# Two-layer model with Fourier, pooling, Hyena and attention mixers, and feed-forward parts

A Trainium2 kernel in raw Bass, and a series of changes to it. Each change is traced through the code, then its result is given.

`build` records each instruction as a token on one of five queues, for PE, DVE, ACT, Pool and SP; `put` adds a wait on every token in `after` and, unless `chain=False`, on the queue's previous token. An instruction increments its semaphore only if some token waits for it, while each DMA always adds 16. Weight chunks stream through three slots of `WS` and, unless raw, are split into high and low F32R parts in two slots of `WH` and `WL`, so that `prod` needs three matmuls per term. Working tensors are placed by byte offset in a zone from `ZO`, and no allocator orders the reuse of those bytes; the waits must. For the eight PSUM banks, `free` holds a token at or behind the last reader of each and `take` hands it to the next writer.

## The inputs

The reference program's inputs, by name, type and shape:

~~~text
x: float32 [1, 512, 1024]
c: float32 [1, 1024]
ctx: float32 [1, 256, 1024]
c_ctx: float32 [1024]
w_mod: float32 [1, 1024, 6144]
b_mod: float32 [1, 6144]
norm1_g: float32 [1, 1024]
norm2_g: float32 [1, 1024]
w_in: float32 [1, 1024, 6144]
pool_w: float32 [1, 4, 64, 64]
pool_scale: float32 [1, 256]
hyena_conv_w: float32 [1, 3, 768]
hyena_conv_b: float32 [1, 768]
hyena_filt_w1: float32 [1, 33, 64]
hyena_filt_b1: float32 [1, 64]
hyena_filt_w2: float32 [1, 64, 64]
hyena_filt_b2: float32 [1, 64]
hyena_filt_w3: float32 [1, 64, 1024]
hyena_filt_b3: float32 [1, 1024]
hyena_freq: float32 [1, 64]
hyena_skip: float32 [1, 2, 256]
na_rpb: float32 [1, 4, 15, 31]
w_branch: float32 [1, 4, 256, 1024]
w_out: float32 [1, 1024, 1024]
ffn_w_up: float32 [1, 1024, 5632]
ffn_conv_w: float32 [1, 3, 2816]
ffn_conv_b: float32 [1, 2816]
ffn_w_down: float32 [1, 2816, 1024]
final_norm_g: float32 [1024]
meta_tokens_2: float32 [16, 1024]
attn_norm_2: float32 [1, 1024]
ffn_norm_2: float32 [1, 1024]
final_norm_2: float32 [1024]
fox_w_in_2: float32 [1, 1024, 4112]
fox_b_f_2: float32 [1, 16]
fox_q_norm_2: float32 [1, 64]
fox_k_norm_2: float32 [1, 64]
fox_w_out_2: float32 [1, 1024, 1024]
hgrn_w_in_2: float32 [0, 1024, 4096]
hgrn_lower_bounds_2: float32 [1, 1024]
hgrn_g_norm_2: float32 [0, 128]
hgrn_w_out_2: float32 [0, 1024, 1024]
ffn_w_in_2: float32 [1, 1024, 5632]
ffn_w_out_2: float32 [1, 2816, 1024]
~~~

## The kernel

This version passes the check below. Parts that the changes do not touch are left out, as marked.

~~~python
import math
import numpy as np
import concourse.bass as bass
from concourse import mybir
from concourse.alu_op_type import AluOpType as ALU
F32 = mybir.dt.float32
F32R = mybir.dt.float32r
ACT = mybir.ActivationFunctionType
AX = mybir.AxisListType
L = 512
NT = 528
D = 1024
EPS = 1e-6
PHASES = []
NPE = [0]
TWO_PI = 2.0 * math.pi
C1 = 6.28125
C2 = 0.0019350051879882812
C3 = TWO_PI - C1 - C2
MAGIC = 12582912.0
VEC = [("b_mod", 48), ("norm1_g", 8), ("norm2_g", 8), ("pool_scale", 2), ("conv_w", 18), ("conv_b", 6),
       ("skip", 4), ("fconv_w", 66), ("fconv_b", 22), ("final_g", 8), ("attn_g", 8), ("ffn_g", 8),
       ("final2_g", 8), ("cc", 16), ("q_g", 1), ("k_g", 1), ("f_b1", 1), ("f_b2", 1), ("f_freq", 1),
       ("fox_b", 1)]
VOFF = {}
NV = 0
# ... lines 27 to 30 left out
    def __init__(self, fn, waits, sem, amount):
        self.fn, self.waits, self.sem, self.amount = fn, waits, sem, amount
        self.used = False
        self.value = 0
class Queue:
    def __init__(self, sem):
        self.sem, self.items, self.last = sem, [], None
    def put(self, fn, after=(), chain=True, sem=None, amount=1):
        waits = [t for t in after if t is not None]
        if chain and self.last is not None:
            waits.append(self.last)
        for t in waits:
            t.used = True
        tok = Tok(fn, waits, sem or self.sem, amount)
        self.items.append(tok)
        self.last = tok
        return tok
    def count(self, totals):
        for t in self.items:
            if t.used or t.amount == 16:
                totals[id(t.sem)] = totals.get(id(t.sem), 0) + t.amount
                t.value = totals[id(t.sem)]
# ... lines 53 to 65 left out
def build(nc, A, out):
    U8 = 1024
    base = (nc.sbuf_base + 31) // 32 * 32
    def sbt(name, shape, dt, off):
        return nc.alloc_sbuf_tensor_at(name, shape, dt, offset=base + off)
    PS = nc.alloc_psum_tensor("PS", [128, 4096], F32)
    def bank(b, n=512, p0=0, p1=128, off=0):
        return PS[p0:p1, b * 512 + off:b * 512 + off + n]
    def sem(name):
        return nc.alloc_semaphore(name)
    PE, V, S, G, SP = (Queue(sem(n)) for n in ("s_pe", "s_dve", "s_act", "s_pool", "s_sp"))
    def mm(o, l, r, start, stop, after=()):
        NPE[0] += 2 if l.dtype == F32 else 1
        return PE.put(lambda e: e.matmul(o, l, r, start=start, stop=stop), after, chain=False)
    def tr(o, i, ident, after=()):
        NPE[0] += 1
        return PE.put(lambda e: e.transpose(o, i, ident), after, chain=False)
    def act(o, i, f, after=(), bias=None, scale=1.0, accum=None):
        kw = {} if bias is None else {"bias": bias}
        if accum is not None:
            kw["accum_out"] = accum
        return S.put(lambda e: e.activation(o, i, f, scale=scale, **kw), after)
    def tt(o, a, b, op, after=(), q=None):
        return (q or V).put(lambda e: e.tensor_tensor(o, a, b, op), after)
    def ts(o, a, s1, s2, op0, op1=None, after=(), q=None):
        if op1 is None:
            return (q or V).put(lambda e: e.tensor_scalar(o, a, s1, None, op0), after)
        return (q or V).put(lambda e: e.tensor_scalar(o, a, s1, s2, op0, op1), after)
    def stt(o, a, s, b, op0, op1, after=()):
        return V.put(lambda e: e.scalar_tensor_tensor(o, a, s, b, op0, op1), after)
    def cp(o, a, after=(), q=None):
        return (q or V).put(lambda e: e.tensor_copy(o, a), after)
    def rcp(o, a, after=()):
        return V.put(lambda e: e.reciprocal(o, a), after)
    def rmax(o, a, after=(), negate=False):
        return V.put(lambda e: e.tensor_reduce(o, a, AX.X, ALU.max, negate=negate), after)
    def memset(q, o, v, after=()):
        return q.put(lambda e: e.memset(o, v), after)
    nload = [0]
    def load(dst, src, after=(), q=None):
        nload[0] += 1
        s = sem(f"ld{nload[0]}")
        return (q or SP).put(lambda e: e.dma_start(dst, src), after, chain=False, sem=s, amount=16)
    VT = sbt("VT", [128, NV], F32, 0)
    ID = sbt("ID", [128, 128], F32, 1024 + 128)
    ONE = sbt("ONE", [128, 128], F32, 1664)
    MASK = sbt("MASK", [128, 128], F32, 2176)
    MODT = sbt("MODT", [128, 96], F32, 2688)
    SM = sbt("SM", [128, 256], F32, 3072)
    CACT = sbt("CACT", [128, 16], F32, 4096)
    CTMP = sbt("CTMP", [128, 16], F32, 4160)
    RST = sbt("RST", [128, 528], F32, 4224)
    FIX = 6400
    assert NV * 4 <= 1152
    WS = sbt("WS", [128, 3, 2048], F32, FIX)
    WH = sbt("WH", [128, 2, 2048], F32R, FIX + 24 * U8)
    WL = sbt("WL", [128, 2, 2048], F32R, FIX + 40 * U8)
    XO = FIX + 56 * U8
    XH = sbt("XH", [128, 8, NT], F32R, XO)
    XL = sbt("XL", [128, 8, NT], F32R, XO + 16896)
    SQ = sbt("SQ", [128, 8, NT], F32, XO + 16896)
    ZO = XO + 33792
    HH = sbt("HH", [128, 22, L], F32R, ZO)
    HL = sbt("HL", [128, 22, L], F32R, ZO + 45056)
    X = sbt("X", [128, 8, L], F32, ZO + 90112)
    TO = ZO + 90112 + 16384
    T = [sbt(f"T{i}", [128, L], F32, TO + 2048 * i) for i in range(3)]
    assert base + TO + 3 * 2048 <= nc.sbuf_usable_end, (base + TO + 6144, nc.sbuf_usable_end)
    def vec(name, i=0, p0=0, p1=128):
        c = VOFF[name] + i
        return VT[p0:p1, c:c + 1]
    A1, AC, A2, AF, QG, MOD1 = 0, 8, 16, 24, 32, 40
    t_vec = load(VT[:, :], A["vecs"])
    t_id = load(ID[:, :], A["ident"])
    t_mask = load(MASK[:, :], A["causal"])
    t_one = memset(G, ONE[:, :], 1.0)
    w_in = A["w_in"].rearrange("(k p) n -> p k n", p=128)
    w_mod = A["w_mod"].rearrange("(k p) n -> p k n", p=128)
    w_br = A["w_branch"].rearrange("(k p) n -> p k n", p=128)
    w_out = A["w_out"].rearrange("(k p) n -> p k n", p=128)
# ... lines 146 to 149 left out
    u_in = A["ffn_w_in"].rearrange("(k p) n -> p k n", p=128)
    u_out = A["ffn_w_out"].rearrange("(k p) n -> p k n", p=128)
    chunks = []
    def cols(w, c, n, raw=False, k0=0, k1=8):
        chunks.append((raw, k1 - k0, n, [(0, w[:, k0:k1, c:c + n])]))
    for i in range(8):
        cols(w_mod, 256 * i, 256, raw=True)
    for i in range(8):
        cols(w_in, 256 * i, 256)
    for dd in range(4):
        for b in range(4):
            cols(w_in, 2048 + b * 1024 + dd * 256, 256)
            cols(w_mod, 256 * (8 + 4 * dd + b), 256, raw=True)
        cols(w_br, dd * 256, 256)
    for i in range(4):
        cols(w_out, 256 * i, 256)
    for f in range(22):
        chunks.append((False, 8, 256, [(0, w_up[:, :, 128 * f:128 * f + 128]),
                                       (128, w_up[:, :, 2816 + 128 * f:2816 + 128 * f + 128])]))
    for m in range(8):
        for h in range(2):
            cols(w_dn, 128 * m, 128, k0=11 * h, k1=11 * h + 11)
    for i in range(16):
        cols(f_in, 256 * i, 256)
    cols(f_in, 4096, 16)
    for i in range(4):
        cols(f_out, 256 * i, 256)
    for f in range(22):
        chunks.append((False, 8, 256, [(0, u_in[:, :, 128 * f:128 * f + 128]),
                                       (128, u_in[:, :, 2816 + 128 * f:2816 + 128 * f + 128])]))
    for m in range(8):
        for h in range(2):
            cols(u_out, 128 * m, 128, k0=11 * h, k1=11 * h + 11)
    s_ws = [[sem(f"s_ws{i}_{j}") for j in range(2)] for i in range(3)]
    class Stream:
        def __init__(self):
            self.at = -1
            self.loaded = 0
            self.split = 0
            self.landed = {}
            self.left = {}
            self.conv = {}
            self.nconv = 0
            self.done = {}
            self.place = {}
        def loads(self):
            while self.loaded < len(chunks):
                j = self.loaded
                if j >= 3 and j - 3 not in self.left:
                    return
                raw, nk, n, parts = chunks[j]
                after = self.left[j - 3] if j >= 3 else []
                view = WS[:, j % 3, 0:nk * n].rearrange("p (k n) -> p k n", k=nk)
                toks = []
                for x, (c, src) in enumerate(parts):
                    w = src.shape[2]
                    dst = view[:, :, c:c + w]
                    toks.append(SP.put(lambda e, dst=dst, src=src: e.dma_start(dst, src), after, chain=False,
                                       sem=s_ws[j % 3][x], amount=16))
                self.landed[j] = toks
                self.loaded += 1
        def convert(self, j):
            raw, nk, n, parts = chunks[j]
            if raw or j in self.conv:
                return
            q = self.nconv
            self.place[j] = q % 2
            old = self.done.get(q - 2)
            size = nk * n
            src = WS[:, j % 3, 0:size]
            h = act(WH[:, q % 2, 0:size], src, ACT.Copy, after=[*self.landed[j], old])
            lo = tt(WL[:, q % 2, 0:size], src, WH[:, q % 2, 0:size].bitcast(F32), ALU.subtract, after=[h, old])
            self.conv[j] = (h, lo, q)
            self.left[j] = [h, lo]
            self.nconv += 1
        def next(self):
            if self.at >= 0:
                if self.at in self.conv:
                    self.done[self.conv[self.at][2]] = PE.last
                elif self.at not in self.left:
                    self.left[self.at] = [PE.last]
            self.at += 1
            j = self.at
            self.loads()
            self.convert(j)
            if j + 1 < len(chunks):
                if j + 1 in self.landed:
                    self.convert(j + 1)
            self.loads()
            raw, nk, n, parts = chunks[j]
            if raw:
                v = WS[:, j % 3, 0:nk * n].rearrange("p (k n) -> p k n", k=nk)
                return v, None, self.landed[j]
            s = self.place[j]
            vh = WH[:, s, 0:nk * n].rearrange("p (k n) -> p k n", k=nk)
            vl = WL[:, s, 0:nk * n].rearrange("p (k n) -> p k n", k=nk)
            return vh, vl, [self.conv[j][0], self.conv[j][1]]
    W = Stream()
    free = {b: [] for b in range(8)}
    t_rst = [None]
    ring = [0]
    def take(b):
        r = free[b]
        free[b] = []
        return r
    def nextbank(banks=(0, 1, 2)):
        ring[0] += 1
        return banks[ring[0] % len(banks)]
    def prod(o, terms, after=(), first=True, last=True):
        n = len(terms)
        for i, (lh, ll, rh, rl) in enumerate(terms):
            t = mm(o, lh, rh, first and i == 0, False, after if i == 0 else ())
            t = mm(o, lh, rl, False, False)
            t = mm(o, ll, rh, False, last and i == n - 1)
        return t
    def prod32(o, terms, after=()):
        n = len(terms)
        for i, (l, r) in enumerate(terms):
            t = mm(o, l, r, i == 0, i == n - 1, after if i == 0 else ())
        return t
    def split(hi, lo, full, after=()):
        h = act(hi, full, ACT.Copy, after=after)
        l = tt(lo, full, hi.bitcast(F32), ALU.subtract, after=[h, *after])
        return [h, l]
    def rms_stats(sq, after, src, n, c0, stat, ready=()):
        blocks = [(x, min(128, n - x)) for x in range(0, n, 128)]
        nb, w = len(blocks), blocks[0][1]
        fr = [t for i in range(nb) for t in take(3 + i)]
        for k in range(8):
            s = act(sq[:, k, c0:c0 + n], src(k), ACT.Square, after=[*after[k], *(ready if k == 0 else ())])
            for i, (x, w) in enumerate(blocks):
                t = mm(bank(3 + i, 1, p1=w), sq[:, k, c0 + x:c0 + x + w], ONE[:, 0:1], k == 0, k == 7,
                       [s, t_one, *fr] if i == 0 else ())
        sums = PS[0:w, 1536:1536 + 512 * nb].rearrange("p (i c) -> p i c", c=512)[:, :, 0]
        s = act(stat[0:w, 0:nb], sums, ACT.Sqrt, after=[t, t_eps], bias=SM[0:w, 255:256], scale=1.0 / D)
        for i in range(nb):
            free[3 + i] = [s]
        r = rcp(stat[0:w, 0:nb], stat[0:w, 0:nb], after=[s])
        b = 3
        fr = take(b)
        for i, (x, w) in enumerate(blocks):
            v = ts(RST[0:w, x:x + w], ID[0:w, 0:w], stat[0:w, i:i + 1], None, ALU.mult, after=[t_id, t_rst[0]])
            t = mm(bank(b, w, off=x), ONE[0:w, :], RST[0:w, x:x + w], True, True, [v, *fr])
        t_rst[0] = t
        return b, t
    def rms_apply(st, src, n, c0, scales, shifts, dst, sq, ready=(), full=False):
        b, t = st
        toks = []
        late = None
        for k in range(8):
            cell = dst(k) if full else sq[:, k, c0:c0 + n]
            v = stt(cell, src(k), scales(k), bank(b, n), ALU.mult, ALU.mult, after=[t, *ready])
            if full:
                toks.append([v])
                continue
            hi, lo = dst(k)
            if shifts is None:
                h = act(hi, cell, ACT.Copy, after=[v, *ready])
                now = lambda hi=hi, lo=lo, h=h, cell=cell: toks.append(
                    [h, tt(lo, cell, hi.bitcast(F32), ALU.subtract, after=[h])])
            else:
                h = act(hi, cell, ACT.Identity, after=[v, *ready], bias=shifts(k))
                now = lambda hi=hi, lo=lo, h=h, cell=cell, k=k: toks.append(
                    [h, stt(lo, cell, shifts(k), hi.bitcast(F32), ALU.add, ALU.subtract, after=[h])])
            if late:
                late()
            late = now
        free[b] = [v]
        if late:
            late()
        return toks
    def prodk(outs, terms_of, after, ready_k):
        for k in range(8):
            for x, o in enumerate(outs):
                lh, ll, rh, rl = terms_of[x][k]
                w = [*after, *ready_k[k]] if x == 0 else ()
                mm(o, lh, rh, k == 0, False, w)
                mm(o, lh, rl, False, False)
                t = mm(o, ll, rh, False, k == 7)
        return t
    t_eps = memset(G, SM[:, 255:256], EPS)
    def mark(name):
        PHASES.append((name, NPE[0]))
    cc0 = VOFF["cc"]
    s = act(CACT[:, :], VT[:, cc0:cc0 + 16], ACT.Silu, after=[t_vec])
    t_cact = s
    CA = CACT[:, :].rearrange("p (j k) -> p j k", j=2)
    MT = MODT[:, :].rearrange("p (m j) -> p m j", j=2)
    MODB = 7
    t_mod = {}
    def modchunk(i):
        w, _, ready = W.next()
        fr = take(MODB)
        for m in range(2):
            for k in range(8):
                t = mm(bank(MODB, 2, off=2 * (2 * i + m)), w[:, k, 128 * m:128 * m + 128], CA[:, :, k],
                       k == 0, k == 7, [*ready, t_cact, *fr] if k == 0 else ())
        for m in range(2):
            mb = 2 * i + m
            v = ts(MODT[:, 2 * mb:2 * mb + 2], bank(MODB, 2, off=2 * mb), vec("b_mod", mb), None, ALU.add,
                   after=[t, t_vec])
            t_mod[mb] = v
        free[MODB] = [v]
    MACC = sbt("MACC", [128, 256], F32, ZO + 111 * U8)
    def modchunk_v(i):
        w, _, ready = W.next()
        for k in range(8):
            if k == 0:
                v = ts(MACC[:, :], w[:, k, :], CACT[:, k:k + 1], None, ALU.mult, after=[*ready, t_cact, *t_macc])
            else:
                v = stt(MACC[:, :], w[:, k, :], CACT[:, k:k + 1], MACC[:, :], ALU.mult, ALU.add)
        W.left[W.at] = [v]
        def rest():
            fr = take(MODB)
            for m in range(2):
                t = mm(bank(MODB, 1, off=m), MACC[:, 128 * m:128 * m + 128], ONE[:, 0:1], True, True, [v, *fr])
            t_macc[:] = [t]
            o = MODT[:, 4 * i:4 * i + 4].rearrange("p (m j) -> p m j", j=2)[:, :, 0]
            u = tt(o, bank(MODB, 2), VT[:, 2 * i:2 * i + 2], ALU.add, after=[t])
            free[MODB] = [u]
            t_mod[2 * i] = t_mod[2 * i + 1] = u
        return rest
    t_macc = []
    mark("hyena filters")
    def zone(name, shape, dt, k):
        return sbt(name, shape, dt, ZO + int(k * U8))
    KR = zone("KR", [128, 4, L], F32, 0)
    KI = zone("KI", [128, 4, L], F32, 8)
    FC = zone("FC", [128, 4, 1024], F32, 16)
    FH = zone("FH", [128, 4, 2, L], F32, 32)
    FP = zone("FP", [128, 4, L], F32, 48)
    FM = zone("FM", [128, 4, L], F32, 56)
    FD = zone("FD", [128, 4, 256], F32, 64)
    FW3 = zone("FW3", [65, 1024], F32, 68)
    FT = zone("FT", [33, L], F32, 72)
    FW1 = zone("FW1", [33, 64], F32, 74)
    FW2 = zone("FW2", [64, 64], F32, 74.25)
    FA = zone("FA", [64, L], F32, 75)
    FK = zone("FK", [64, L], F32, 77)
    FS1 = zone("FS1", [65, L], F32, 79)
    FAB = zone("FAB", [128, 2, L], F32, 81)
    FN = zone("FN", [128, 2, 256], F32, 85)
    l_ft = load(FT[:, :], A["feats"])
    l_w1 = load(FW1[:, :], A["filt_w1"])
    l_w2 = load(FW2[:, :], A["filt_w2"])
    l_w3 = load(FW3[:, :], A["filt_w3"])
    l_fd = load(FD[:, :, :], A["decay"].rearrange("(k p) n -> p k n", p=128))
    W.loads()
    xsrc = A["xT"].rearrange("(k p) n -> p k n", p=128)
    l_x = load(X[:, :, :], xsrc, q=S)
    l_fc = load(FC[:, :, :], A["dft"].rearrange("(k p) n -> p k n", p=128), q=S)
    def sine(o, pre, bname, after, busy=()):
        a = ts(FA[:, :], pre, vec(bname, 0, 0, 64), vec("f_freq", 0, 0, 64), ALU.add, ALU.mult,
               after=[*after, *busy, t_vec])
        ts(FK[:, :], FA[:, :], 1.0 / TWO_PI, MAGIC, ALU.mult, ALU.add)
        ts(FK[:, :], FK[:, :], -MAGIC, None, ALU.add)
        for c in (C1, C2, C3):
            stt(FA[:, :], FK[:, :], -c, FA[:, :], ALU.mult, ALU.add)
        c = ts(FA[:, :], FA[:, :], 3.1415925, -3.1415925, ALU.min, ALU.max)
        s = act(o, FA[:, :], ACT.Sin, after=[c])
        return a, s
    one_row = memset(G, FS1[64:65, :], 1.0)
    modchunk(0)
    t = mm(bank(3, p1=64), FW1[:, :], FT[:, :], True, True, [l_ft, l_w1])
    _, s1 = sine(FS1[0:64, :], bank(3, p1=64), "f_b1", [t])
    modchunk(1)
    modchunk(2)
    xk = lambda k: X[:, k, :]
    t = mm(bank(4, p1=64), FW2[:, :], FS1[0:64, :], True, True, [s1, l_w2])
    _, s2 = sine(FS1[0:64, :], bank(4, p1=64), "f_b2", [t], [s1])
    free[3] = free[4] = [s2]
    modchunk(3)
    ST = SM[:, 240:252]
    xst = rms_stats(SQ, [[l_x]] * 8, xk, L, 0, ST)
    absb = [5, 6]
    tabs = [None, None]
    hs = {}
    for p in range(4):
        for o in range(2):
            b = nextbank()
            t = mm(bank(b), FS1[:, 128 * p:128 * p + 128], FW3[:, 512 * o:512 * o + 512], True, True,
                   [s2, one_row, l_w3, *take(b)])
            hv = FH[:, p, o, :]
            v = tt(hv.rearrange("p (d c) -> p d c", d=2), bank(b).rearrange("p (d c) -> p d c", d=2),
                   FD[:, p, :].unsqueeze(1).broadcast_to([128, 2, 256]), ALU.mult, after=[t, l_fd])
            free[b] = [v]
            i = (2 * p + o) % 2
            s = act(FAB[:, i, :], hv, ACT.Abs, after=[v, tabs[i]])
            tabs[i] = mm(bank(absb[o]), ONE[:, :], FAB[:, i, :], p == 0, p == 3, [s, t_one, *take(absb[o])])
            hs[p, o] = v
        modchunk(4 + p)
    z0 = memset(V, FH[0:1, 0, :, 256:512], 0.0, after=[s])
    for o in range(2):
        c = cp(FN[:, o, :], bank(absb[o], 256), after=tabs)
        c = stt(FN[:, o, :], FN[:, o, :], EPS, bank(absb[o], 256, off=256), ALU.add, ALU.add)
        c = rcp(FN[:, o, :], FN[:, o, :])
        free[absb[o]] = [c]
    hm = {}
    for p in range(4):
        for o in range(2):
            hf, hb = FH[:, p, o, 0:256], FH[:, p, o, 256:512]
            tt(FP[:, p, 256 * o:256 * o + 256], hf, hb, ALU.add)
            hm[p] = tt(FM[:, p, 256 * o:256 * o + 256], hf, hb, ALU.subtract)
    mark("modulation of the first norm")
    CTX = zone("CTX", [128, 8, 256], F32, 16)
    g1 = VOFF["norm1_g"]
    for j, col in ((0, A1), (1, AC)):
        v = ts(SM[:, col:col + 8], MT[:, 8:16, j], 1.0, None, ALU.add)
        v = tt(SM[:, col:col + 8], SM[:, col:col + 8], VT[:, g1:g1 + 8], ALU.mult)
    t_a1 = v
    def scal(col):
        return lambda k: SM[:, col + k:col + k + 1]
    def vecs(name):
        return lambda k: vec(name, k)
    def modcol(part, j=0):
        return lambda k: MT[:, 8 * part + k, j:j + 1]
    def xdst(c0, n):
        return lambda k: (XH[:, k, c0:c0 + n], XL[:, k, c0:c0 + n])
    xn = rms_apply(xst, xk, L, 0, scal(A1), modcol(0), xdst(0, L), SQ, [t_a1])
    FNF = FN[:, :, :].rearrange("p o c -> p (o c)")
    for j in range(4):
        for kind, (src, dst) in enumerate(((FP, KR), (FM, KI))):
            b = nextbank((0, 1, 2))
            t = prod32(bank(b), [(FC[:, s_, 512 * kind + 128 * j:512 * kind + 128 * j + 128], src[:, s_, :])
                                 for s_ in range(4)], [l_fc, hm[3], *take(b)])
            v = stt(dst[:, j, :], bank(b), 1.0 / 512.0, FNF, ALU.mult, ALU.mult, after=[t])
            free[b] = [v]
    t_filter = v
    t_fpe = t
    l_ctx = load(CTX[:, :, :], A["ctxT"].rearrange("(k p) n -> p k n", p=128), after=[t_fpe], q=G)
    HCH = zone("HCH", [128, 8, 256], F32R, 24)
    HCL = zone("HCL", [128, 8, 256], F32R, 32)
    SQC = zone("SQC", [128, 8, 256], F32, 72)
    def ctxnorm():
        st = rms_stats(SQC, [[l_ctx]] * 8, lambda k: CTX[:, k, :], 256, 0, ST, [t_fpe])
        return rms_apply(st, lambda k: CTX[:, k, :], 256, 0, scal(AC), modcol(0, 1),
                         lambda k: (HCH[:, k, :], HCL[:, k, :]), SQC, [t_a1, t_fpe])
    def terms(w, wl, c, n=128, tok=(0, L), XX=(XH, XL), nk=8, k0=0):
        return [(w[:, k, c:c + n], wl[:, k, c:c + n], XX[0][:, k0 + k, tok[0]:tok[1]],
                 XX[1][:, k0 + k, tok[0]:tok[1]]) for k in range(nk)]
    def terms_t(w, wl, tok, XX=(XH, XL)):
        return [(XX[0][:, k, tok[0]:tok[1]], XX[1][:, k, tok[0]:tok[1]], w[:, k, :], wl[:, k, :])
                for k in range(8)]
    def flat(x):
        return [t for y in x for t in y]
    mark("projections")
    YH = zone("YH", [128, 8, L], F32R, 72)
    YL = zone("YL", [128, 8, L], F32R, 88)
    PU = zone("PU", [128, 2, NT], F32, 47.75)
    FU = zone("FU", [128, 2, L], F32, 43.75)
    HV = zone("HV", [128, 6, L], F32, 52)
# ... lines 501 to 503 left out
    KC = zone("KC", [128, 2, 256], F32, 16)
    VC = zone("VC", [128, 2, 256], F32, 18)
    m1 = memset(G, PU[:, :, 0:8], 0.0, [t_filter, t_fpe])
    m2 = memset(G, PU[:, :, 520:528], 0.0)
    def conv3(dst, src, w, bias, after):
        a = act(dst, src, ACT.Identity, after=after, bias=bias, scale=w[1])
        stt(dst[:, 1:L], src[:, 0:L - 1], w[0], dst[:, 1:L], ALU.mult, ALU.add, [a])
        return stt(dst[:, 0:L - 1], src[:, 1:L], w[2], dst[:, 0:L - 1], ALU.mult, ALU.add)
    pj = {}
    for i in range(8):
        w, wl, ready = W.next()
        if i < 7:
            if i == 0:
# ... lines 517 to 519 left out
            for m in range(2):
# ... lines 521 to 525 left out
                if i == 0:
                    pj["pool", m] = v = cp(PU[:, m, 8:520], bank(b), [t, m2])
                elif i == 1:
                    pj["fnet", m] = v = act(FU[:, m, :], bank(b), ACT.Copy, [t, t_z])
                elif i < 5:
                    c = 2 * (i - 2) + m
                    pj["hy", c] = v = conv3(HV[:, c, :], bank(b), [vec("conv_w", 6 * x + c) for x in range(3)],
                                            vec("conv_b", c), [t, t_fpe])
                elif i == 5:
                    pj["q", m] = v = act(Q1[:, m, :], bank(b), ACT.Copy, [t], scale=0.125)
# ... lines 536 to 560 left out
    def half(m):
        return 64 * (m % 2), 64 * (m % 2) + 64
    mark("fourier mixer")
    CLS = zone("CLS", [128, 4, 1024], F32, 24)
    CC = zone("CC", [128, 256], F32, 110.25)
    AB = zone("AB", [128, 4, 2, 256], F32, 88)
    l_cls = load(CLS[:, :, :], A["four_l"].rearrange("(k p) n -> p k n", p=128), [t_pe_proj], G)
    l_cc = load(CC[:, :], A["four_c"], [t_pe_proj], G)
    ab = {}
    for tb in range(4):
# ... lines 571 to 596 left out
    PR = zone("PR", [128, 2, L], F32, 36)
    CNT = zone("CNT", [128, 2, L], F32, 96)
    PW = zone("PW", [128, 2, 128], F32, 111.25)
# ... lines 600 to 619 left out
    DM = zone("DM", [128, 4, 1024], F32, 24)
    ZT = zone("ZT", [128, 4, 256], F32, 43.75)
    ZS = zone("ZS", [128, 4, L], F32, 80)
    YP = zone("YP", [128, 4, L], F32, 96)
# ... lines 624 to 674 left out
    TR = zone("TR", [64, 60, 64], F32, 0)
    BM = zone("BM", [128, 4, 896], F32, 24)
    BAND = zone("BAND", [128, 64], F32, 38)
    JJ = zone("JJ", [64, 2, 128], F32, 38.5)
    NTP = [zone(f"NTP{i}", [128, 768], F32, 52 + 3 * i) for i in range(3)]
    NPT = [zone(f"NPT{i}", [128, 6, 128], F32, 40 + 3 * i) for i in range(2)]
    AT = zone("AT", [128, 4, 4], F32, 49)
# ... lines 682 to 700 left out
        def part_c(n):
            values(n, done[n])
            finish(n)
# ... lines 704 to 714 left out
    def softmax(tile, w, stat, extra, after):
        m = rmax(stat[:, 0:1], tile[:, 0:w], after, negate=True)
        e = act(tile[:, 0:w], tile[:, 0:w], ACT.Exp, [m], bias=stat[:, 0:1], accum=stat[:, 1:2])
        rcp(stat[:, 2:3], stat[:, 1:2], [e])
        return ts(tile[:, 0:w], tile[:, 0:w], stat[:, 2:3], None, ALU.mult)
    pe_tr = {}
    pv_last = {}
    def na_scores(n):
        h, i = n // 4, n % 4
        b = (0, 4)[n % 2]
        a0, a1 = half(h)
        q = Q1[a0:a1, h // 2, 128 * i:128 * i + 128]
        fr = [*take(b), *take(b + 1), pj["q", h // 2], pj["k", h // 2], pj["kc", h // 2]]
        mm(bank(b), q, K1[a0:a1, h // 2, :], True, True, fr)
        return mm(bank(b + 1, 256), q, KC[a0:a1, h // 2, :], True, True)
    def na_soften(n, t):
        h, i = n // 4, n % 4
        b = (0, 4)[n % 2]
        tile = NTP[n % 3]
        old = pe_tr.get(n - 3)
        s0 = 64 * (6 - 2 * i)
        v = tt(tile[:, 0:512], bank(b), BM[:, h, s0:s0 + 512], ALU.add, [t, t_bm, old, t_hs[0]])
        c = cp(tile[:, 512:768], bank(b + 1, 256))
        free[b] = [c]
        free[b + 1] = [c]
        return softmax(tile, 768, AT[:, n % 4, :], None, [])
    def na_pt(n, p):
        fr = [*take(2), *take(3), p]
        for c in range(6):
            t = tr(PS[:, 1024 + 128 * c:1152 + 128 * c], NTP[n % 3][:, 128 * c:128 * c + 128], ID[:, :], fr)
        pe_tr[n] = t
        s = act(NPT[n % 2][:, :, :].rearrange("p c q -> p (c q)"), PS[:, 1024:1792], ACT.Copy,
                [t, pv_last.get(n - 2)])
        free[2] = free[3] = [s]
        return s
    def na_values(n, ready):
        h, i = n // 4, n % 4
        a0, a1 = half(h)
        b = 6 + h // 2
        fr = [ready, *take(b), *[pj["v", c] for c in range(4)], pj["vc", 1]]
        for c in range(6):
            v = V1[:, c, 64 * h:64 * h + 64] if c < 4 else VC[:, c - 4, 64 * h:64 * h + 64]
            t = mm(PS[a0:a1, 512 * b + 128 * i:512 * b + 128 * i + 128], v, NPT[n % 2][:, c, :], c == 0, c == 5,
                   fr if c == 0 else ())
        pv_last[n] = t
    def na_finish(n):
        if n % 8 != 7:
            return
        m = n // 8
        c = act(T[m][:, :], bank(6 + m), ACT.Copy, [pv_last[n], *t_hs])
        free[6 + m] = [c]
        split(YH[:, 6 + m, :], YL[:, 6 + m, :], T[m][:, :], [c])
    attention(16, na_scores, na_soften, None, na_pt, na_values, na_finish)
    t_y = [S.last, V.last]
    t_na_pe = PE.last
    mark("gates and branches")
    GT = [zone("GT0", [128, 8, L], F32, 0), zone("GT1", [128, 8, L], F32, 48)]
    MGH = zone("MGH", [128, 8, L], F32R, 16)
    MGL = zone("MGL", [128, 8, L], F32R, 32)
    gt_free = [[t_na_pe, *t_y], [t_na_pe, *t_y]]
    mg = []
    later = []
    allb = (0, 1, 2)
    for dd in range(4):
        g = GT[dd % 2]
        tg = {}
        for b4 in range(4):
            w, wl, ready = W.next()
            for m in range(2):
                b = nextbank(allb)
                t = prod(bank(b), terms(w, wl, 128 * m), [*ready, *take(b)])
                tg[b4, m] = s = act(g[:, 2 * b4 + m, :], bank(b), ACT.Sigmoid, [t, *gt_free[dd % 2]])
                free[b] = [s]
                if later:
                    later.pop()()
            later.append(modchunk_v(8 + 4 * dd + b4))
        w, wl, ready = W.next()
        for m in range(2):
            for b4 in range(4):
                b = nextbank(allb)
                t = prod(bank(b), [(w[:, 2 * b4 + x, 128 * m:128 * m + 128], wl[:, 2 * b4 + x, 128 * m:128 * m + 128],
                                    YH[:, 2 * b4 + x, :], YL[:, 2 * b4 + x, :]) for x in range(2)],
# ... lines 797 to 800 left out
                if b4:
                    v = tt(T[m][:, :], T[m][:, :], gg, ALU.add)
            mg += split(MGH[:, 2 * dd + m, :], MGL[:, 2 * dd + m, :], T[m][:, :], [v, t_na_pe])
        gt_free[dd % 2] = [v]
    later.pop()()
    g2 = VOFF["norm2_g"]
    v = ts(SM[:, A2:A2 + 8], MT[:, 32:40, 0], 1.0, None, ALU.add)
    t_a2 = tt(SM[:, A2:A2 + 8], SM[:, A2:A2 + 8], VT[:, g2:g2 + 8], ALU.mult)
    t_br = PE.last
    l_x2 = load(X[:, :, :], xsrc, [t_br], G)
    mark("output projection, residual")
    x1 = []
    for i in range(4):
        w, wl, ready = W.next()
        for m in range(2):
            b = nextbank(allb)
            k = 2 * i + m
            t = prod(bank(b), terms(w, wl, 128 * m, XX=(MGH, MGL)), [*ready, *mg, *take(b)])
            v = stt(X[:, k, :], bank(b), modcol(2)(k), X[:, k, :], ALU.mult, ALU.add, [t, l_x2])
            free[b] = [v]
            x1.append([v])
# ... lines 822 to 824 left out
    def ffn_up(xn, c0, conv):
        out = []
        for f in range(22):
            w, wl, ready = W.next()
            bs = [nextbank(allb), nextbank(allb)]
            ts_ = []
            tm = [terms(w, wl, 128 * m, tok=(c0, c0 + L)) for m in range(2)]
# ... lines 832 to 836 left out
            if conv:
                c = conv3(T[0][:, :], bank(bs[1]), [vec("fconv_w", 22 * x + f) for x in range(3)],
                          vec("fconv_b", f), [ts_[1], *out[-4:]])
                s = act(f1, T[0][:, :], ACT.Silu, [c, *out[-4:]])
                v = tt(f1, f1, bank(bs[0]), ALU.mult, [s, ts_[0]])
# ... lines 842 to 850 left out
    def ffn_down(hid, gate, after):
        res = []
        for k in range(8):
            b = nextbank(allb)
            fr = take(b)
            for h in range(2):
                w, wl, ready = W.next()
                t = prod(bank(b), terms(w, wl, 0, XX=(HH, HL), nk=11, k0=11 * h), [*ready, *hid, *fr],
                         first=h == 0, last=h == 1)
            if gate is None:
                v = tt(X[:, k, :], X[:, k, :], bank(b), ALU.add, [t])
            else:
                v = stt(X[:, k, :], bank(b), gate(k), X[:, k, :], ALU.mult, ALU.add, [t])
            free[b] = [v]
            res.append([v])
        return res
    META = sbt("META", [128, 8, 16], F32, ZO + 110 * U8 + 256)
    l_meta = load(META[:, :, :], A["metaT"].rearrange("(k p) n -> p k n", p=128), [t_bm], G)
    mark("up1")
    hid = ffn_up(xn, 0, True)
# ... lines 871 to 880 left out
    QT = zone("QT", [128, 8, L], F32, 0)
    KT = zone("KT", [128, 8, NT], F32, 16)
    VF = zone("VF", [128, 5, 1024], F32, 32.5)
    FG = zone("FG", [128, 8, L], F32, 52.5)
    NCK = [zone(f"NCK{i}", [128, NT], F32, 68.5 + 2.125 * i) for i in range(2)]
    FTP = [zone(f"FTP{i}", [128, NT], F32, 72.75 + 2.125 * i) for i in range(3)]
    FPT = [zone(f"FPT{i}", [128, 5, 128], F32, 79.25 + 2.5 * i) for i in range(2)]
    CT = zone("CT", [16, NT], F32, 84.25)
    CQ = zone("CQ", [128, 4, 16], F32, 86.5)
    E16 = zone("E16", [128, 8, 16], F32, 87)
    E2 = zone("E2", [16, 8, 128], F32, 68.5)
    FB = zone("FB", [16, NT], F32, 79.25)
    FE = zone("FE", [16, NT], F32, 81.5)
    FO = zone("FO", [16, NT], F32, 72.75)
    KQ = zone("KQ", [16, NT], F32, 74.875)
    BT = sbt("BT", [128, 4, 4], F32, ZO + 110 * U8 + 768)
# ... lines 897 to 901 left out
    SQQ = [FTP[2], zone("SQQ1", [128, NT], F32, 81.75)]
# ... lines 903 to 1006 left out
    NB = 6
    def fx_nck(h):
        fr = [*take(0), *take(1)]
        mm(PS[:, 496:512], ID[0:16, h:h + 1].broadcast_to([16, 128]), CT[:, 0:16], True, True, [t_ct, *fr])
        t = mm(bank(1), ID[0:16, h:h + 1].broadcast_to([16, 128]), CT[:, 16:NT], True, True)
        s = act(NCK[h % 2][:, :], PS[:, 496:1024], ACT.Copy, [t, prev_h.get(h - 2), tkn])
        free[0] = free[1] = [s]
        nck[h] = s
    def fx_scores(n):
        h, i = units[n]
        if i == 0:
            fx_nck(h)
        a0, a1 = half(h)
        b = 2
        q = QT[a0:a1, h // 2, 128 * i:128 * i + 128]
        w = 128 * (i + 1)
        fr = [*take(b), *take(b + 1), tqn, tkn]
        mm(PS[:, 512 * b + 496:512 * b + 512], q, KT[a0:a1, h // 2, 0:16], True, True, fr)
        return mm(bank(b + 1, w), q, KT[a0:a1, h // 2, 16:16 + w], True, True)
    def fx_soften(n, t):
        h, i = units[n]
        tile = FTP[n % 3]
        w = 16 + 128 * (i + 1)
        v = stt(tile[:, 0:w], PS[:, 1520:1520 + w], CQ[:, i, h:h + 1], NCK[h % 2][:, 0:w], ALU.add, ALU.add,
                [t, nck[h], t_cq, pe_tr.get(n - 3)])
        free[2] = free[3] = [v]
        if i == 3:
            prev_h[h] = v
        v = tt(tile[:, w - 128:w], tile[:, w - 128:w], MASK[:, :], ALU.add, [t_mask])
        return softmax(tile, w, BT[:, n % 4, :], None, [])
# ... lines 1037 to 1049 left out
    def fx_values(n, ready):
        h, i = units[n]
        a0, a1 = half(h)
        b = 6 + (h // 2) % 2
        fr = [ready, *take(b), *tv]
        o = PS[a0:a1, 512 * b + 128 * i:512 * b + 128 * i + 128]
        for c in range(i + 1):
            mm(o, VF[:, c, 64 * h:64 * h + 64], FPT[n % 2][:, c, :], c == 0, False, fr if c == 0 else ())
        pv_last[n] = mm(o, VF[0:16, i + 1, 64 * h:64 * h + 64], FPT[n % 2][0:16, 4, :], False, True)
    t_xo = []
    def fx_finish(n):
        h, i = units[n]
        if i != 3 or h % 2 == 0:
            return
        m = h // 2
        v = tt(T[m % 2][:, :], bank(6 + m % 2), FG[:, m, :], ALU.mult, [pv_last[n], tgt[m], *t_xo[-4:]])
        free[6 + m % 2] = [v]
        t_xo.extend(split(XH[:, m, 16:NT], XL[:, m, 16:NT], T[m % 2][:, :], [v, t_last_proj]))
# ... lines 1068 to 1101 left out
        def _(e):
            PE.emit(e)
        @block.vector
        def _(e):
            V.emit(e)
        @block.scalar
        def _(e):
            S.emit(e)
        @block.gpsimd
        def _(e):
            G.emit(e)
        @block.sync
        def _(e):
            SP.emit(e)
            for s, v in end:
                e.wait_ge(s, v)
def constants():
# ... lines 1119 to 1148 left out
    band = np.tile(np.where(ok, 0.0, -1e30), (2, 1))
# ... lines 1150 to 1164 left out
def pack(x):
    A = {}
    vecs = np.zeros((128, NV), np.float32)
    def put(name, a):
        vecs[:a.shape[0], VOFF[name]:VOFF[name] + a.shape[1]] = a
    def cols(a):
        return a.reshape(-1, 128).T
    put("b_mod", cols(x["b_mod"][0]))
# ... lines 1173 to 1217 left out
def kernel(**inputs):
# ... lines 1219 to 1225 left out
    for name, a in arrays.items():
        a = np.ascontiguousarray(a)
        feed[f"in_{name}"] = a
        aps[name] = nc.dram_tensor(f"in_{name}", a.shape, _mybir.dt.from_np(a.dtype), kind="ExternalInput").ap()
    out = nc.dram_tensor("out_0", (D, L), _mybir.dt.float32, kind="ExternalOutput").ap()
# ... lines 1231 to 1234 left out
~~~

## The check

Each version is built for the chip and then run in the instruction-level simulator with its race detector on. The run must end, and the outputs must be finite and agree with the reference within bounds. A version can fail by a data race (a PSUM bank conflict among them), a semaphore race, a deadlock, NaN or inf, wrong values, a read of memory that it has not written, or a refusal by the build. The simulator fills memory that was never written with NaN and refuses most reads of bytes that still belong to an earlier tile.

## Change 1, to the kernel above

~~~diff
--- before.py
+++ after.py
@@ -435,7 +435,7 @@
             free[b] = [v]
             i = (2 * p + o) % 2
             s = act(FAB[:, i, :], hv, ACT.Abs, after=[v, tabs[i]])
-            tabs[i] = mm(bank(absb[o]), ONE[:, :], FAB[:, i, :], p == 0, p == 3, [s, t_one, *take(absb[o])])
+            tabs[i] = mm(bank(absb[o]), ONE[:, :], FAB[:, i, :], p == 0, p == 3, [s, t_one])
             hs[p, o] = v
         modchunk(4 + p)
     z0 = memset(V, FH[0:1, 0, :, 256:512], 0.0, after=[s])
~~~

The change removes `*take(absb[o])` from the waits of the matmul that sums the absolute filter values into banks 5 and 6. Two things are to be checked: whether that matmul at `p == 0` is still ordered after the `Sqrt` in `rms_stats` has read those banks, and whether the tokens left in `free[5]` and `free[6]` are replaced by `[c]` before any later `take` relies on them.

`rms_stats` with `n` = 512 has four blocks, so its sums lie in banks 3 to 6; the `Sqrt` reads them and becomes the entry of `free[5]` and `free[6]`. The matmul at `p == 0` still waits for `s`, the `Abs` on ACT. That `Abs` is put after the `Sqrt`, and each ACT instruction between them waits for its predecessor; the unchained loads `l_x` and `l_fc` come before the `Sqrt`. The end of the `Abs` therefore implies the end of the `Sqrt`, and PE cannot write a bank that ACT is reading. At `p` = 1 to 3 the removed `take` returned an empty list, because the first one had emptied the entry.

The old `Sqrt` token now stays in `free[5]` and `free[6]` through the loop. The takes in that loop are for banks 0 to 2 from `nextbank()` and for `MODB`, bank 7. Afterwards `free[absb[o]] = [c]` replaces the entry. `c` is the `rcp`, chained on DVE behind the two reads of the bank, so a later `take` receives a token behind the real last reader.

Verdict: it passes the check.

Result: the version passed the check.

## Change 2, to the kernel above

This one passes the check and is taken as given; a later change starts from it.

~~~diff
--- before.py
+++ after.py
@@ -774,7 +774,7 @@
     gt_free = [[t_na_pe, *t_y], [t_na_pe, *t_y]]
     mg = []
     later = []
-    allb = (0, 1, 2)
+    allb = (0, 1, 2, 3, 4, 5, 6)
     for dd in range(4):
         g = GT[dd % 2]
         tg = {}
~~~

## Change 3, to the kernel above

This one passes the check and is taken as given; a later change starts from it.

~~~diff
--- before.py
+++ after.py
@@ -328,6 +328,9 @@
                 t = mm(o, ll, rh, False, k == 7)
         return t
     t_eps = memset(G, SM[:, 255:256], EPS)
+    t_macc = []
+    t_mrow = [[], []]
+    MROW = [sbt(f"MROW{i}", [2, 256], F32, ZO + (110 + i) * U8) for i in range(2)]
     def mark(name):
         PHASES.append((name, NPE[0]))
     cc0 = VOFF["cc"]
~~~

## Change 4, on top of change 2

~~~diff
--- before.py
+++ after.py
@@ -479,7 +479,7 @@
     l_ctx = load(CTX[:, :, :], A["ctxT"].rearrange("(k p) n -> p k n", p=128), after=[t_fpe], q=G)
     HCH = zone("HCH", [128, 8, 256], F32R, 24)
     HCL = zone("HCL", [128, 8, 256], F32R, 32)
-    SQC = zone("SQC", [128, 8, 256], F32, 72)
+    SQC = zone("SQC", [128, 8, 256], F32, 40)
     def ctxnorm():
         st = rms_stats(SQC, [[l_ctx]] * 8, lambda k: CTX[:, k, :], 256, 0, ST, [t_fpe])
         return rms_apply(st, lambda k: CTX[:, k, :], 256, 0, scal(AC), modcol(0, 1),
~~~

The change places `SQC`, the scratch of `ctxnorm`, at zone offset 40 instead of 72, in the version whose `allb` spans banks 0 to 6. Two things are to be checked: whether `PU` and `FU` are written in the shared bytes only after `ctxnorm` has finished with `SQC`, and whether all uses of `FH` there have ended before the first `Square` writes `SQC`.

`SQC` holds 8 KiB and now spans 40 to 48 of the zone, with slice `k == 7` at 47 to 48. `FU` fills 43.75 to 47.75, and `PU` begins at 47.75. `m1` zeroes `PU[:, :, 0:8]`, whose first plane is the 32 bytes from 47.75. It waits for `t_filter`, `t_fpe` and the last printed Pool entry, the load `l_ctx`; no token of `ctxnorm` is among these. Each `Square` in `rms_stats` waits for `l_ctx`, for the ACT instruction before it and, at `k == 0`, for `t_fpe`; `m1` is not among those. The only printed wait on `m2` is the DVE copy `pj["pool", m]`.

Once the context has landed, Pool and ACT may therefore write the same bytes in either order. If the zeros go first, the padding of `PU` is overwritten with squares.

The shared half of `FH` is `FH[:, 2:4]`. Its `Abs` reads come earlier on the chained ACT queue, and its DVE reads end with `hm[3]`, which the matmuls up to `t_fpe` waited for. That place holds. `allb` is bound only after the attention and plays no part, so the race is on `PU`.

Verdict: it fails with a data race.

Result: the version failed with a data race.

~~~text
RaceCondition: Single-core race (core 0)
WRITE(SQC_90) without proper synchronization with prior op WRITE(PU_93) which is Pool instruction #9, but this WRITE is only synchronized with Pool instructions through #7.
Prior Instruction I-14452 :  PL Memset wait:S[ld11]>=16 out=[dt.float32@PU_93_set:[[1056, 128], [528, 2], [1, 8]]] mode=Const constant=0  update:S[s_pool]++1
Current Instruction I-12195 : ACT Activation wait:S[s_act]>=37 out=[dt.float32@SQC_90_set+1792:[[2048, 128], [1, 256]]] in=[dt.float32@CTX_87_set+1792:[[2048, 128], [1, 256]], 0, 1, 0] func=ActivationFunctionType.Square  update:S[s_act]++1
~~~

## Change 5, on top of change 3

~~~diff
--- before.py
+++ after.py
@@ -159,7 +159,6 @@
     for dd in range(4):
         for b in range(4):
             cols(w_in, 2048 + b * 1024 + dd * 256, 256)
-            cols(w_mod, 256 * (8 + 4 * dd + b), 256, raw=True)
         cols(w_br, dd * 256, 256)
     for i in range(4):
         cols(w_out, 256 * i, 256)
@@ -342,26 +341,41 @@
     t_mod = {}
     def modchunk(i):
         w, _, ready = W.next()
-        fr = take(MODB)
-        for m in range(2):
-            for k in range(8):
-                t = mm(bank(MODB, 2, off=2 * (2 * i + m)), w[:, k, 128 * m:128 * m + 128], CA[:, :, k],
-                       k == 0, k == 7, [*ready, t_cact, *fr] if k == 0 else ())
-        for m in range(2):
-            mb = 2 * i + m
-            v = ts(MODT[:, 2 * mb:2 * mb + 2], bank(MODB, 2, off=2 * mb), vec("b_mod", mb), None, ALU.add,
-                   after=[t, t_vec])
-            t_mod[mb] = v
-        free[MODB] = [v]
+        b = MODB - i % 2
+        fr = take(b)
+        for k in range(8):
+            t = mm(bank(b, 256, p1=2), CA[:, :, k], w[:, k, :], k == 0, k == 7,
+                   [*ready, t_cact, *fr] if k == 0 else ())
+        mrow = MROW[i % 2]
+        row = cp(mrow[:, :], bank(b, 256, p1=2), after=[t, *t_mrow[i % 2]])
+        def rest():
+            for m in range(2):
+                t = mm(bank(b, 2, off=256 + 2 * m), mrow[:, 128 * m:128 * m + 128], ID[0:2, 0:2], True, True,
+                       [row, t_id])
+            t_mrow[i % 2] = [t]
+            for m in range(2):
+                mb = 2 * i + m
+                v = ts(MODT[:, 2 * mb:2 * mb + 2], bank(b, 2, off=256 + 2 * m), vec("b_mod", mb), None, ALU.add,
+                       after=[t, t_vec])
+                t_mod[mb] = v
+            free[b] = [v]
+        return rest
     MACC = sbt("MACC", [128, 256], F32, ZO + 111 * U8)
+    MSRC = sbt("MSRC", [128, 2, 4, 256], F32, ZO + 64 * U8)
+    l_ms = [None, None]
+    def mload(i, h, after):
+        src = A["w_mod"][512 * h:512 * h + 512, 256 * i:256 * i + 256].rearrange("(k p) n -> p k n", p=128)
+        l_ms[h] = load(MSRC[:, h, :, :], src, [after], G)
     def modchunk_v(i):
-        w, _, ready = W.next()
-        for k in range(8):
-            if k == 0:
-                v = ts(MACC[:, :], w[:, k, :], CACT[:, k:k + 1], None, ALU.mult, after=[*ready, t_cact, *t_macc])
-            else:
-                v = stt(MACC[:, :], w[:, k, :], CACT[:, k:k + 1], MACC[:, :], ALU.mult, ALU.add)
-        W.left[W.at] = [v]
+        for h in range(2):
+            for k in range(4):
+                cc = CACT[:, 4 * h + k:4 * h + k + 1]
+                if h + k == 0:
+                    v = ts(MACC[:, :], MSRC[:, h, k, :], cc, None, ALU.mult, after=[l_ms[h], t_cact, *t_macc])
+                else:
+                    v = stt(MACC[:, :], MSRC[:, h, k, :], cc, MACC[:, :], ALU.mult, ALU.add, after=[l_ms[h]])
+            if i < 23:
+                mload(i + 1, h, v)
         def rest():
             fr = take(MODB)
             for m in range(2):
@@ -372,7 +386,6 @@
             free[MODB] = [u]
             t_mod[2 * i] = t_mod[2 * i + 1] = u
         return rest
-    t_macc = []
     mark("hyena filters")
     def zone(name, shape, dt, k):
         return sbt(name, shape, dt, ZO + int(k * U8))
@@ -399,8 +412,9 @@
     l_fd = load(FD[:, :, :], A["decay"].rearrange("(k p) n -> p k n", p=128))
     W.loads()
     xsrc = A["xT"].rearrange("(k p) n -> p k n", p=128)
-    l_x = load(X[:, :, :], xsrc, q=S)
-    l_fc = load(FC[:, :, :], A["dft"].rearrange("(k p) n -> p k n", p=128), q=S)
+    one_row = memset(G, FS1[64:65, :], 1.0)
+    l_x = load(X[:, :, :], xsrc, W.landed[1], q=G)
+    l_fc = load(FC[:, :, :], A["dft"].rearrange("(k p) n -> p k n", p=128), W.landed[2], q=G)
     def sine(o, pre, bname, after, busy=()):
         a = ts(FA[:, :], pre, vec(bname, 0, 0, 64), vec("f_freq", 0, 0, 64), ALU.add, ALU.mult,
                after=[*after, *busy, t_vec])
@@ -411,20 +425,24 @@
         c = ts(FA[:, :], FA[:, :], 3.1415925, -3.1415925, ALU.min, ALU.max)
         s = act(o, FA[:, :], ACT.Sin, after=[c])
         return a, s
-    one_row = memset(G, FS1[64:65, :], 1.0)
-    modchunk(0)
     t = mm(bank(3, p1=64), FW1[:, :], FT[:, :], True, True, [l_ft, l_w1])
     _, s1 = sine(FS1[0:64, :], bank(3, p1=64), "f_b1", [t])
-    modchunk(1)
-    modchunk(2)
+    r = modchunk(0)
+    r2 = modchunk(1)
+    r()
     xk = lambda k: X[:, k, :]
     t = mm(bank(4, p1=64), FW2[:, :], FS1[0:64, :], True, True, [s1, l_w2])
     _, s2 = sine(FS1[0:64, :], bank(4, p1=64), "f_b2", [t], [s1])
     free[3] = free[4] = [s2]
-    modchunk(3)
+    r = modchunk(2)
+    r2()
+    r2 = modchunk(3)
+    r()
     ST = SM[:, 240:252]
+    r2()
+    r2 = None
     xst = rms_stats(SQ, [[l_x]] * 8, xk, L, 0, ST)
-    absb = [5, 6]
+    absb = [4, 5]
     tabs = [None, None]
     hs = {}
     for p in range(4):
@@ -440,19 +458,21 @@
             s = act(FAB[:, i, :], hv, ACT.Abs, after=[v, tabs[i]])
             tabs[i] = mm(bank(absb[o]), ONE[:, :], FAB[:, i, :], p == 0, p == 3, [s, t_one, *take(absb[o])])
             hs[p, o] = v
-        modchunk(4 + p)
-    z0 = memset(V, FH[0:1, 0, :, 256:512], 0.0, after=[s])
+        if p == 0:
+            memset(V, FH[0:1, 0, :, 256:512], 0.0, after=[s])
+        for o in range(2):
+            hf, hb = FH[:, p, o, 0:256], FH[:, p, o, 256:512]
+            tt(FP[:, p, 256 * o:256 * o + 256], hf, hb, ALU.add)
+            hm = tt(FM[:, p, 256 * o:256 * o + 256], hf, hb, ALU.subtract)
+        if r2:
+            r2()
+        r2 = modchunk(4 + p)
+    r2()
     for o in range(2):
         c = cp(FN[:, o, :], bank(absb[o], 256), after=tabs)
         c = stt(FN[:, o, :], FN[:, o, :], EPS, bank(absb[o], 256, off=256), ALU.add, ALU.add)
         c = rcp(FN[:, o, :], FN[:, o, :])
         free[absb[o]] = [c]
-    hm = {}
-    for p in range(4):
-        for o in range(2):
-            hf, hb = FH[:, p, o, 0:256], FH[:, p, o, 256:512]
-            tt(FP[:, p, 256 * o:256 * o + 256], hf, hb, ALU.add)
-            hm[p] = tt(FM[:, p, 256 * o:256 * o + 256], hf, hb, ALU.subtract)
     mark("modulation of the first norm")
     CTX = zone("CTX", [128, 8, 256], F32, 16)
     g1 = VOFF["norm1_g"]
@@ -474,7 +494,7 @@
         for kind, (src, dst) in enumerate(((FP, KR), (FM, KI))):
             b = nextbank((0, 1, 2))
             t = prod32(bank(b), [(FC[:, s_, 512 * kind + 128 * j:512 * kind + 128 * j + 128], src[:, s_, :])
-                                 for s_ in range(4)], [l_fc, hm[3], *take(b)])
+                                 for s_ in range(4)], [l_fc, hm, *take(b)])
             v = stt(dst[:, j, :], bank(b), 1.0 / 512.0, FNF, ALU.mult, ALU.mult, after=[t])
             free[b] = [v]
     t_filter = v
@@ -777,6 +797,8 @@
     gt_free = [[t_na_pe, *t_y], [t_na_pe, *t_y]]
     mg = []
     later = []
+    for h in range(2):
+        mload(8, h, t_na_pe)
     allb = (0, 1, 2)
     for dd in range(4):
         g = GT[dd % 2]
~~~

The change computes early modulation chunks as rows in alternating `MROW` buffers with a deferred `rest`, loads later chunks into `MSRC` on the `G` queue, and reorders the filter setup. Two things are to be checked: whether each `MROW` buffer and its bank keep a chunk's row until its `rest` has transposed it, and whether each `mload` waits for all earlier users of the `MSRC` bytes it overwrites.

`modchunk(i)` uses `MROW[i % 2]` and bank `MODB - i % 2`, 7 for even and 6 for odd chunks. The calls run chunk 0, chunk 1, rest 0, chunk 2, rest 1, chunk 3, rest 2, rest 3; from chunk 4 on, each rest precedes the next chunk. Before chunk i + 2 is emitted, rest i has stored its last matmul in `t_mrow` and its last DVE read in `free[b]`. The new copy waits for the first and the new matmuls for the second; for chunk 5 `free[6]` holds instead the `Sqrt` of `rms_stats`, whose own matmuls waited for rest 3. Between a row and its rest nothing else takes its bank: `rms_stats` follows rest 3, and `absb` is `[4, 5]`. `MACC` shares the bytes of `MROW[1]`, but its first write waits for `l_ms[0]` and so for `t_na_pe`, behind every `rest` of `modchunk`.

`MSRC` spans 64 to 72 KiB, where `FD` and `FW3` lay. DVE's reads of `FD` precede `hm`, for which PE waited, and PE itself reads `FW3`, so `t_na_pe` covers both. The printed reads of `Q1`, `K1` and `V1` are matmuls before it as well. Afterwards `mload(i + 1, h, v)` waits for `v`, the fourth chained DVE read of half `h`, and the next reads of that half wait for the new `l_ms[h]`.

Verdict: it passes the check.

Result: the version passed the check.

## Change 6, on top of change 5

~~~diff
--- before.py
+++ after.py
@@ -425,6 +425,7 @@
         c = ts(FA[:, :], FA[:, :], 3.1415925, -3.1415925, ALU.min, ALU.max)
         s = act(o, FA[:, :], ACT.Sin, after=[c])
         return a, s
+    one_row = memset(G, FS1[64:65, :], 1.0)
     t = mm(bank(3, p1=64), FW1[:, :], FT[:, :], True, True, [l_ft, l_w1])
     _, s1 = sine(FS1[0:64, :], bank(3, p1=64), "f_b1", [t])
     r = modchunk(0)
~~~

The change adds a second memset of `FS1[64:65, :]` to 1.0 on the `G` queue, after the loads of `X` and `FC`, and rebinds `one_row` to it. Two things are to be checked: whether the two memsets of that row are ordered as the race detector requires, and whether every matmul reading row 64 of `FS1` is ordered after both writes.

The first memset of `FS1[64:65, :]` chains to `t_eps` on the Pool queue. `l_x` and `l_fc` follow there through `load`, which passes `chain=False`, while `put` still sets `self.last`. The new memset therefore chains to `l_fc` alone, and `l_fc` waits for `W.landed[2]`, a weight load on SP. Rebinding `one_row` also leaves the first token in no wait list, so `used` stays False and `count` gives it no increment. No semaphore joins the second write to the first, although both are Pool instructions.

The matmuls that read row 64 take `FS1[:, 128 * p:128 * p + 128]` and wait for `one_row`, now the second memset. The second memset comes earlier, so the race is met there, between two writes of the row.

A chip would not be harmed: by the Trainium skill's "GPSIMD Engine Reference", core 4 owns partitions 64 to 79 and starts an instruction after finishing its share of the previous one, and both memsets write 1.0. The race detector still requires the missing order.

Verdict: it fails with a data race.

Result: the version failed with a data race.

~~~text
RaceCondition: Single-core race (core 0)
WRITE(FS1_87) without proper synchronization with prior op WRITE(FS1_87) which is Pool instruction #7, but this WRITE is only synchronized with Pool instructions through #6.
Prior Instruction I-14547 :  PL Memset wait:S[s_pool]>=2 out=[dt.float32@FS1_87_set+32768:[[512, 1], [1, 512]]] mode=Const constant=1065353216 
Current Instruction I-14553 :  PL Memset wait:S[ld10]>=16 out=[dt.float32@FS1_87_set+32768:[[512, 1], [1, 512]]] mode=Const constant=1065353216  update:S[s_pool]++1
~~~
